# A change to a kernel

A Trainium2 kernel in raw Bass. Each change is traced through the code before it is run; then its result is given, and at the end why.

## The inputs

From the reference program:

~~~python
D_MODEL = 1024
BATCH = 1
SEQ = 256
DEPTH = 2
DEC_BATCH = 8
DEC_SEQ = 8
PAST_LEN = 2048
PAGE_SIZE = 128
N_META = 16
MIX_WIDTH = D_MODEL
POOL_WIDTH = MIX_WIDTH // 2
CONV_WIDTH = MIX_WIDTH - POOL_WIDTH
POOL_WINDOWS = (2, 4, 8, 16)
N_POOL_GROUPS = len(POOL_WINDOWS)
POOL_GROUP = POOL_WIDTH // N_POOL_GROUPS
POOL_BUF = max(POOL_WINDOWS) - 1
CONV_KERNEL = 31
CONV_BUF = CONV_KERNEL - 1
IN_COLS = POOL_WIDTH + 2 * CONV_WIDTH
D_FF = ((8 * D_MODEL // 3 + 255) // 256) * 256
N_EXPERTS = 8
TOP_K = 2
EXPERT_FF = 7 * D_MODEL // 2
N_DENSE = (DEPTH + 1) // 2
N_MOE = DEPTH // 2
RMS_EPS = 1e-6
LN_EPS = 1e-5
kernel_name = 'hybrid_pool_conformer_conv_decoder_step'
_drawn_inputs = setup_inputs
def setup_inputs(seed: int = 0) -> dict:
    key = jax.random.key(seed)
    ks = jax.random.split(key, 24)
    f32 = jnp.float32
    def nrm(k, shape, scale):
        return jax.random.normal(k, shape, f32) * scale
    return {
        'x_prompt': nrm(ks[0], (BATCH, SEQ, D_MODEL), 1.0),
        'x_sample': nrm(ks[1], (DEC_BATCH, DEC_SEQ, D_MODEL), 1.0),
        'state_pool': nrm(ks[2], (DEPTH, DEC_BATCH, POOL_BUF, POOL_WIDTH), 1.0),
        'state_conv': nrm(ks[3], (DEPTH, DEC_BATCH, CONV_BUF, CONV_WIDTH), 0.5),
        'meta_tokens': nrm(ks[4], (N_META, D_MODEL), 1.0),
        'norm1_g': 1.0 + nrm(ks[5], (DEPTH, D_MODEL), 0.02),
        'w_in': nrm(ks[6], (DEPTH, D_MODEL, IN_COLS), D_MODEL ** -0.5),
        'pool_w': nrm(ks[7], (DEPTH, N_POOL_GROUPS, POOL_GROUP, POOL_GROUP), POOL_GROUP ** -0.5),
        'pool_scale': 1.0 + nrm(ks[8], (DEPTH, POOL_WIDTH), 0.02),
        'conv_dw_w': nrm(ks[9], (DEPTH, CONV_KERNEL, CONV_WIDTH), CONV_KERNEL ** -0.5),
        'conv_dw_b': nrm(ks[10], (DEPTH, CONV_WIDTH), 0.02),
        'conv_ln_g': 1.0 + nrm(ks[11], (DEPTH, CONV_WIDTH), 0.02),
        'conv_ln_b': nrm(ks[12], (DEPTH, CONV_WIDTH), 0.02),
        'conv_pw_w': nrm(ks[13], (DEPTH, CONV_WIDTH, CONV_WIDTH), CONV_WIDTH ** -0.5),
        'w_out': nrm(ks[14], (DEPTH, MIX_WIDTH, D_MODEL), MIX_WIDTH ** -0.5),
        'norm2_g': 1.0 + nrm(ks[15], (DEPTH, D_MODEL), 0.02),
        'ffn_w_gate': nrm(ks[16], (N_DENSE, D_MODEL, D_FF), D_MODEL ** -0.5),
        'ffn_w_up': nrm(ks[17], (N_DENSE, D_MODEL, D_FF), D_MODEL ** -0.5),
        'ffn_w_down': nrm(ks[18], (N_DENSE, D_FF, D_MODEL), D_FF ** -0.5),
        'router_w': nrm(ks[19], (N_MOE, D_MODEL, N_EXPERTS), D_MODEL ** -0.5),
        'moe_w_gate': nrm(ks[20], (N_MOE, N_EXPERTS, D_MODEL, EXPERT_FF), D_MODEL ** -0.5),
        'moe_w_up': nrm(ks[21], (N_MOE, N_EXPERTS, D_MODEL, EXPERT_FF), D_MODEL ** -0.5),
        'moe_w_down': nrm(ks[22], (N_MOE, N_EXPERTS, EXPERT_FF, D_MODEL), EXPERT_FF ** -0.5),
        'final_norm_g': 1.0 + nrm(ks[23], (D_MODEL,), 0.02),
    }
def setup_inputs(seed=0):
    import zlib
    import numpy as np
    out = dict(_drawn_inputs(seed))
    spreads = {}
    factors = {}
    for name, (base, spread) in spreads.items():
        noise = np.random.default_rng([zlib.crc32(name.encode()), seed]).standard_normal(out[name].shape)
        drawn = base * np.exp(spread * noise) if base else spread * noise
        out[name] = jnp.asarray(drawn.astype(out[name].dtype))
    for name, factor in factors.items():
        out[name] = (out[name] * factor).astype(out[name].dtype)
    return out
~~~

## The kernel

This version passes the check below. Parts that the changes do not touch are left out, as marked.

~~~python
from contextlib import ExitStack
import concourse.bass as bass
from concourse import mybir
F32 = mybir.dt.float32
F32R = mybir.dt.float32r
I32 = mybir.dt.int32
U32 = mybir.dt.uint32
ALU = mybir.AluOpType
ACT = mybir.ActivationFunctionType
AX_X = mybir.AxisListType.X
ds = bass.ds
P = 128
MM_BANKS = 6
# ... lines 14 to 17 left out
def hybrid_trunk(nc, x_prompt, x_sample, state_pool, state_conv, meta_tokens, norm1_g, w_in, pool_w,
# ... lines 19 to 22 left out
    SEQ, META = x_prompt.shape[1], meta_tokens.shape[0]
    DB, DS = x_sample.shape[0], x_sample.shape[1]
    L = w_in.shape[0]
    PW = state_pool.shape[3]
    CW = state_conv.shape[3]
    PB, CB = state_pool.shape[2], state_conv.shape[2]
    TAPS = conv_dw_w.shape[1]
# ... lines 30 to 32 left out
    KD = D // P
    TP = META + SEQ
    T = TP + DB * DS
    TT = T // 3
    KC = CW // P
    NG = PW // P
    NFT = FF // P
    WINDOWS = [2 << g for g in range(NG)]
    assert (L, KD, KC, NG, T % 3) == (2, 8, 4, 4, 0) and TT <= P
    PSEG, CSEG = PB + TP, CB + TP
# ... lines 43 to 56 stand in the diff
    N_GU = 2 * (FF // 256)
    DOWN_BASE = FFN_BASE + N_GU
    MIX_BASE = [0, DOWN_BASE + sum(len(x) for x in DOWN_PARTS)]
    MOE_BASE = MIX_BASE[1] + MIX_SLOTS
# ... lines 61 to 71 left out
    GROUP = {}
    def plan(*names):
        for name in names:
            GROUP[name] = len(GROUP)
    plan(*[("x", k) for k in range(KD)], ("params",))
# ... lines 77 to 85 stand in the diff
                plan(*[("htok", t, HALF_DONE.index(m)) for t in range(3)])
        plan(*[("state", l, i) for i in range(5)])
        if l == 0:
            plan(*[("gu", u, i) for u in range(FF // 256) for i in range(4)])
            plan(*[("down", m) for m in range(KD)])
    N_GROUPS = len(GROUP)
    with ExitStack() as ctx:
        def sem(name):
            return ctx.enter_context(nc.semaphore(name))
        def sb(name, shape, dt=F32, at=ctx):
            return at.enter_context(nc.sbuf_tensor(name, shape, dt))
# ... lines 97 to 102 left out
        before = sb("before", [P, P])
# ... lines 104 to 111 left out
        NG1, NG2, PSC, DWB, LNG, LNB = (0, KD), (16, KD), (32, NG), (40, KC), (48, KC), (56, KC)
        def col(l, which, k):
            c = which[0] + l * which[1] + k
            return params[:, c:c + 1]
# ... lines 116 to 121 left out
        x_hi = sb("x_hi", [P, KD, T], F32R, dense)
        x_lo = sb("x_lo", [P, KD, T], F32R, dense)
        rstd = sb("rstd", [P, T], F32, dense)
# ... lines 125 to 128 left out
        m_hi = sb("m_hi", [P, KD, T], F32R, mixer)
        m_lo = sb("m_lo", [P, KD, T], F32R, mixer)
        pool_ext = sb("pool_ext", [P, NG, PEXT], F32, mixer)
# ... lines 132 to 135 left out
        y_pool = sb("y_pool", [P, NG, T], F32, mixer)
# ... lines 137 to 192 left out
        ps = ctx.enter_context(nc.psum_tensor("ps", [P, 8, 512], F32))
# ... lines 194 to 197 left out
        hi_done, lo_done, w_used = sem("hi_done"), sem("lo_done"), sem("w_used")
        mm_done, evac = sem("mm_done"), sem("evac")
# ... lines 200 to 202 left out
        sq_ready, sums_done, sums_read = sem("sq_ready"), sem("sums_done"), sem("sums_read")
        ext_zero = sem("ext_zero")
        z_scaled, tanh_done, v_done = sem("z_scaled"), sem("tanh_done"), sem("v_done")
        pooled, pooled_hi, pooled_lo = sem("pooled"), sem("pooled_hi"), sem("pooled_lo")
        m_hi_done = sem("m_hi_done")
        e_hi_done, e_lo_done, y_ready = sem("e_hi_done"), sem("e_lo_done"), sem("y_ready")
        pool_lo_done = sem("pool_lo_done")
# ... lines 210 to 212 left out
        ln_scaled, ln_act, ln_lo = sem("ln_scaled"), sem("ln_act"), sem("ln_lo")
# ... lines 214 to 246 left out
        def samples(ap):
            return ap.rearrange("p (b t) -> p b t", b=DB)
# ... lines 249 to 256 left out
        def raw_slot(i):
            return raw[:, i % RAW, :]
        def blk(w, k0, nk, c0, nc_):
            return w[k0 * P:(k0 + nk) * P, c0:c0 + nc_].rearrange("(k p) n -> p k n", p=P), nk, nc_
# ... lines 261 to 272 stand in the diff
                        out.append(blk(ffn_w_up[0], 0, KD, 256 * u, 256))
                    for c, parts in enumerate(DOWN_PARTS):
                        k0 = 0
                        for nk in parts:
# ... lines 277 to 280 left out
        assert len(SLOTS) == MOE_BASE
        def slot_size(n):
            return SLOTS[n][1] * SLOTS[n][2]
        def is_diag(n):
# ... lines 285 to 291 stand in the diff
        def dense_used():
            out, n_w = [], 0
            for n in range(MOE_BASE):
                b = next(x for x in (MIX_BASE[1], FFN_BASE, 0) if n >= x)
                if b == FFN_BASE and n >= DOWN_BASE:
# ... lines 297 to 299 left out
                    else:
                        n_w += 1
                        out.append((w_used, n_w))
                elif b == FFN_BASE:
                    u, i = divmod(n - b, 2)
# ... lines 305 to 318 stand in the diff
        PASS_USED = [None] * ES
        for j in range(NJ):
            PASS_USED[gate_slot(j) + 1] = (g_done, NJ, j + 1)
            PASS_USED[up_slot(j) + 1] = (u_done, NJ, j + 1)
# ... lines 323 to 337 left out
        def split_hi_dense(act, n):
            r, hi, lo = parts(n, slot_size(n))
            if is_diag(n):
                act.wait_ge(hi_done, n)
                act.sem_inc(hi_done, 1)
# ... lines 343 to 355 left out
            nc.scalar.activation(hi, r, ACT.Copy).then_inc(hi_done, 1)
        def split_lo_dense(dve, n):
            r, hi, lo = parts(n, slot_size(n))
# ... lines 359 to 366 left out
        def split_hi_pass(act, p, i):
            n = MOE_BASE + i
            r, hi, _ = parts(n)
# ... lines 370 to 372 left out
        def split_lo_pass(dve, p, i):
            r, hi, lo = parts(MOE_BASE + i)
# ... lines 375 to 378 left out
        def _(sp):
# ... lines 380 to 390 left out
            def load_expert(p, e):
                for j in range(NJ):
# ... lines 393 to 396 left out
                    for i, w, half, jj in todo:
# ... lines 398 to 404 left out
                        else:
                            src = we[:, 4 * half * P:4 * (half + 1) * P, 512 * jj:512 * (jj + 1)]
                            src = src.rearrange("a (k p) n -> p (a k) n", p=P)
# ... lines 408 to 427 left out
        def _(pool):
            step = [0]
            def link(ins):
                step[0] += 1
                ins.then_inc(pool_step, 1)
                pool.wait_ge(pool_step, step[0])
# ... lines 434 to 447 left out
            def squares(i):
                if i:
                    pool.wait_ge(sums_done, SUMS[("norm", i - 1)] + 1)
                for k in range(KD):
                    pool.wait_ge(evac, h_group(i, k))
# ... lines 453 to 458 left out
            def diagonals(l, k):
                n = MIX_BASE[l] + S_DIAG + k
                (_, _, c, a), taps, _ = SLOTS[n]
                if k == 0:
                    pool.wait_ge(tap_hi_done, 1)
                wait_used_dense(pool, n - SPLIT)
                at = (l * KC + c) * TAPS + a
                nc.gpsimd.tensor_tensor(
                    w_hi[:, n % SPLIT, 0:taps * P].rearrange("p (k n) -> p k n", k=taps),
                    ident[:].unsqueeze(1).broadcast_to([P, taps, P]),
                    tap_hi[:, at:at + taps].bitcast(F32).unsqueeze(2).broadcast_to([P, taps, P]), ALU.mult
                ).then_inc(diag_hi_done, 1)
            def mixer_layer(l):
# ... lines 472 to 477 left out
                squares(2 * l)
                if l == 0:
                    pool.wait_ge(evac, GROUP[("params",)] + 1)
# ... lines 481 to 490 stand in the diff
                        dst = win_sum[:, s % 2, :]
                        lo = 2 * shift - 1
                        link(nc.gpsimd.tensor_tensor(dst[:, lo:PEXT], src[:, lo:PEXT],
                                                     src[:, lo - shift:PEXT - shift], ALU.add))
                        src, shift = dst, 2 * shift
                    mean, win = win_sum[:, (g + 1) % 2, :], WINDOWS[g]
                    link(nc.gpsimd.tensor_scalar(mean[:, PB:PEXT], src[:, PB:PEXT], 1.0 / win, 0.0,
                                                 ALU.mult, ALU.add))
                    link(nc.gpsimd.tensor_tensor(mean[:, PB:PB + win - 1], src[:, PB:PB + win - 1],
                                                 inv_cnt[:, 0:win - 1], ALU.mult))
                    link(nc.gpsimd.tensor_tensor(y_pool[:, g, 0:TP], mean[:, PB:PSEG], pool_ext[:, g, PB:PSEG],
                                                 ALU.subtract))
                    link(nc.gpsimd.tensor_tensor(samples(y_pool[:, g, TP:T])[:, :, 0:DS],
# ... lines 504 to 513 stand in the diff
                                               samples(pool_ext[:, g, PSEG:PEXT])[:, :, DS:PS1]))
                    link(nc.gpsimd.tensor_copy(samples(y[:, g, 0:DB * CB]),
                                               samples(conv_ext[:, g, CSEG:CEXT])[:, :, DS:CS1]))
                pool.sem_inc(packed, 1)
                if l == 0:
                    squares(1)
                else:
                    pool.wait_ge(mm_done, GROUP[("pw", 1, KC - 1)] + 1)
                    for i, g in enumerate((norm2_g[1:2, :], final_norm_g.rearrange("(a d) -> a d", a=1))):
                        pool.dma_start(gb[:, i, :], g.broadcast_to([TT, D])
                                       ).then_inc(gb_landed, 16)
                    pool.wait_ge(gb_landed, 32)
                    pool.wait_ge(gb_landed, 32)
                    for t in range(3):
                        pool.wait_ge(hn_sq, 6)
                        nc.gpsimd.tensor_tensor(hn[:, t, :], yt[:, t, :], gb[:, 0, :], ALU.mult).then_inc(hn_done, 1)
                for i, (dst, rows) in enumerate(state_dsts(l)):
                    pool.wait_ge(evac, GROUP[("state", l, i)] + 1)
# ... lines 532 to 584 left out
        def split_hi_gu(act, i, s):
            r, hi, _ = parts(FFN_BASE + s)
            act.wait_ge(landed[(FFN_BASE + s) % RAW], i * 16 + loads(FFN_BASE + s))
            act.wait_ge(mm_done, i * 12 + (GU0 + 2 * (s - SPLIT + 1)))
            nc.scalar.activation(hi, r, ACT.Copy).then_inc(hi_done, 1)
        def split_lo_gu(dve, i, s):
            r, hi, lo = parts(FFN_BASE + s)
            dve.wait_ge(hi_done, i * 6 + (FFN_BASE + s + 1))
            nc.vector.tensor_tensor(lo, r, hi.bitcast(F32), ALU.subtract).then_inc(lo_done, 1)
        @block.scalar
        def _(act):
            split_to, split_at = splitter(act, split_hi_dense)
# ... lines 597 to 603 left out
            def x_hi_parts(i, l, which, ks=range(KD)):
                for k in ks:
                    if k == 0:
                        act.wait_ge(evac, max(h_group(i, 0), GROUP[("params",)] + 1))
                    act.wait_ge(evac, h_group(i, k))
                    nc.scalar.activation(x_hi[:, k, :], h[:, k, :], ACT.Copy, scale=col(l, which, k)
                                         ).then_inc(x_hi_done, 1)
            def mixer_layer(l):
                b = MIX_BASE[l]
                if l == 0:
# ... lines 614 to 620 stand in the diff
                        nc.scalar.activation(z[:, 2 + i, :], z[:, 2 + i, :], ACT.Tanh, scale=0.5
                                             ).then_inc(tanh_done, 1)
                    act.wait_ge(ext_zero, l + 1)
                    for q, c in enumerate(PE_TILES):
                        if c // 2 == half:
                            act.wait_ge(v_done, 8 * l + 2 * c + 1)
                            nc.scalar.activation(e_hi[:, q, :], conv_ext[:, c, 0:CSEG], ACT.Copy
# ... lines 628 to 650 stand in the diff
                    nc.scalar.activation(z[:, c, :], y[:, c, :], ACT.Silu, scale=col(l, LNG, c), bias=col(l, LNB, c)
# ... lines 652 to 663 stand in the diff
            mixer_layer(0)
            def gate_up(i, uu, split):
                u = i * 3 + uu
                split(2 * uu + 2)
# ... lines 668 to 694 left out
            token_squares([(t, i) for i in (0, 1) for t in range(3)],
                          lambda t, i: act.wait_ge(evac, GROUP[("htok", t, i)] + 1), hn_sq)
            act.wait_ge(evac, GROUP[("state", 1, 0)])
            for i, (_, rows) in enumerate(state_dsts(1)):
                q = GROUP[("state", 1, i)]
                act.wait_ge(mm_done, q + 1)
                nc.scalar.activation(state_io[0:rows, i, :], ps[0:rows, q % MM_BANKS, :], ACT.Copy).then_inc(evac, 1)
# ... lines 702 to 753 left out
        def _(dve):
            split_to, split_at = splitter(dve, split_lo_dense)
            step = [0]
            def link(ins):
                step[0] += 1
                ins.then_inc(dve_step, 1)
                dve.wait_ge(dve_step, step[0])
            def bank(name):
                return ps[:, GROUP[name] % MM_BANKS, :]
            def made(name):
                dve.wait_ge(mm_done, GROUP[name] + 1)
# ... lines 765 to 799 left out
            def mixer_layer(l):
                b = MIX_BASE[l]
                def conv(chains, taps):
                    for j in taps:
                        for c, pr in chains:
                            if pr:
                                src, dst = conv_ext[:, c, j:j + TP], y[:, c, 0:TP]
                            else:
                                src = samples(conv_ext[:, c, CSEG:CEXT])[:, :, j:j + DS]
                                dst = samples(y[:, c, TP:T])
                            if j == (PE_TAPS[-1] if pr and c == PE_TILES[-1] else 0):
                                ins = nc.vector.tensor_scalar(dst, src, tap(l, c, j), col(l, DWB, c), ALU.mult, ALU.add)
                            else:
                                dve.wait_ge(conv_step, conv_n[0] - len(chains) + 1)
                                ins = nc.vector.scalar_tensor_tensor(dst, src, tap(l, c, j), dst, ALU.mult, ALU.add)
                            ins.then_inc(conv_step, 1)
                            conv_n[0] += 1
                OWN = [(DVE_TILE, True), (DVE_TILE, False), (PE_TILES[0], False)]
# ... lines 818 to 831 left out
                for half in (0, 1):
# ... lines 833 to 836 left out
                    for i in (0, 1):
                        g = ("win", l, 2 * WIN_ORDER[s0] + i)
                        made(g)
                        nc.vector.scalar_tensor_tensor(z[:, i, :], bank(g)[:, 0:T], 0.5, rstd[:], ALU.mult, ALU.mult
                                                       ).then_inc(evac, 1)
# ... lines 842 to 844 left out
                    for i in (0, 1):
# ... lines 846 to 849 left out
                        dve.sem_inc(evac, 1)
                    if half == 0:
# ... lines 852 to 855 left out
                        ).then_inc(evac, 1)
                        for i in (0, 1):
# ... lines 858 to 861 left out
                            ).then_inc(evac, 1)
                        dve.wait_ge(ext_zero, l + 1)
                    for i in (0, 1):
                        c = 2 * half + i
                        dve.wait_ge(tanh_done, KC * l + c + 1)
# ... lines 867 to 871 left out
                    dve.wait_ge(v_done, 8 * l + 4 * (half + 1))
                    dve.wait_ge(evac, GROUP[("past_conv", l, 1)] + 1)
                    for q, c in enumerate(PE_TILES):
                        if c // 2 == half:
# ... lines 876 to 890 stand in the diff
                        link(nc.vector.tensor_tensor(y[:, c, 0:TP], bank(("conv", l, c))[:, 0:TP], y[:, c, 0:TP], ALU.add))
                    else:
                        link(nc.vector.tensor_scalar(y[:, c, 0:TP], bank(("conv", l, c))[:, 0:TP], col(l, DWB, c), None,
                                                     ALU.add))
                    dve.sem_inc(evac, 1)
                    dve.sem_inc(y_ready, 1)
                if l == 0:
# ... lines 898 to 927 stand in the diff
                                                   ).then_inc(ln_centred, 1)
                dve.wait_ge(ln_centred, KC * (l + 1))
                dve.sem_inc(sums_read, 1)
                for c in (0, 2):
                    dve.wait_ge(ln_sq, KC * l + c + 2)
# ... lines 933 to 959 stand in the diff
                        made(("wout", l, m))
                        nc.vector.tensor_tensor(h[:, m, :], h[:, m, :], bank(("wout", l, m))[:, 0:T], ALU.add
                                                ).then_inc(evac, 1)
                    if l == 1 and m in HALF_DONE:
                        i = HALF_DONE.index(m)
                        for t in range(3):
                            made(("htok", t, i))
# ... lines 967 to 980 stand in the diff
            def gate_up(i, uu, split):
                u = i * 3 + uu
                split(2 * uu + 2)
                for x in (0, 1):
                    dve.wait_ge(mm_done, u * 4 + (GU0 + x + 1))
                    nc.vector.tensor_tensor(gs[:, x, :], gu_bank(uu, x), rstd[:], ALU.mult).then_inc(gate_scaled, 1)
                dve.wait_ge(gate_scaled, u * 2 + 2)
                dve.sem_inc(evac, 2)
                split(2 * uu + 3)
                for x in (0, 1):
                    dve.wait_ge(mm_done, u * 4 + (GU0 + x + 3))
                    nc.vector.tensor_tensor(us[:, x, :], gu_bank(uu, 2 + x), rstd[:], ALU.mult).then_inc(evac, 1)
                dve.wait_ge(evac, u * 4 + (GU0 + 4))
# ... lines 994 to 1008 left out
            for c, ks in enumerate(DOWN_PARTS):
# ... lines 1010 to 1014 left out
                for i in (0, 1):
# ... lines 1016 to 1018 left out
                    nc.vector.tensor_tensor(hh, hh, bank(name)[:, 0:T], ALU.add).then_inc(evac, 1)
# ... lines 1020 to 1158 left out
        def _(pe):
            def bank(name):
                return ps[:, GROUP[name] % MM_BANKS, :]
            def group(name):
                q = GROUP[name]
                if q >= MM_BANKS:
                    pe.wait_ge(evac, q - MM_BANKS + 1)
                return ps[:, q % MM_BANKS, :]
            def mm3(out, a_hi, a_lo, b_hi, b_lo, start, stop):
                nc.tensor.matmul(out, a_hi, b_hi, start=start, stop=False)
                nc.tensor.matmul(out, a_hi, b_lo, start=False, stop=False)
                return nc.tensor.matmul(out, a_lo, b_hi, start=False, stop=stop)
            def dense_slot(n, ncol):
                size = slot_size(n)
                _, hi, lo = parts(n, size)
                return (x.rearrange("p (k n) -> p k n", n=ncol) for x in (hi, lo))
# ... lines 1175 to 1182 left out
            def token_sums(name, x, ready, count):
                if SUMS[name]:
                    pe.wait_ge(sums_read, SUMS[name])
                pe.wait_ge(ready, count)
# ... lines 1187 to 1189 left out
                ins.then_inc(sums_done, 1)
            def spread(name, n):
                pe.wait_ge(sums_read, SUMS[name])
                pe.wait_ge(factors_done, n)
                nc.tensor.matmul(SUM_BANK, ones[0:TT, :], spread_in, start=True, stop=True).then_inc(sums_done, 1)
            pe.wait_ge(consts, 1)
            pe.wait_ge(x_landed, 16 * len(PIECES))
            for k in range(KD):
# ... lines 1198 to 1200 left out
                ins.then_inc(mm_done, 1)
# ... lines 1202 to 1208 left out
            ins.then_inc(mm_done, 1)
            def project(name_of, n, i, ncol, k_ready):
                out = group(name_of)
                hi, lo = dense_slot(n, ncol)
                nk = slot_size(n) // ncol
                for k in range(nk):
                    if k_ready:
                        k_ready(k)
                    cols = slice(P * i, P * (i + 1))
                    ins = mm3(out[:, 0:T], hi[:, k, cols], lo[:, k, cols], x_hi[:, k, :], x_lo[:, k, :],
                              k == 0, k == nk - 1)
                ins.then_inc(mm_done, 1)
            def split_ready(n):
# ... lines 1222 to 1232 stand in the diff
                spread(("spread norm", 2 * l), 2 * l + 1)
                pe.wait_ge(past_landed, 16 * 3 * (l + 1))
                n_rows = DB * PB
                out = group(("past_pool", l))
# ... lines 1237 to 1239 left out
                ins.then_inc(mm_done, 1)
                for i in (0, 1):
# ... lines 1242 to 1248 left out
                    ins.then_inc(mm_done, 1)
                for s in range(2, S_DIAG):
                    w_in_slot(s)
                def mean_of(c):
                    pe.wait_ge(y_ready, KC * l + Y_ORDER.index(c) + 1)
                    return nc.tensor.matmul(SUM_BANK, ones[:], y[:, c, :], start=(c == Y_ORDER[0]), stop=(c == Y_ORDER[-1]))
                diag_taps = sum(PE_TAPS) * l
                for q, c in enumerate(PE_TILES):
                    out = group(("conv", l, c))
                    pe.wait_ge(e_lo_done, len(PE_TILES) * l + q + 1)
                    for k, (first, end) in enumerate(DIAG_PARTS[q]):
                        n = b + S_DIAG + 2 * q + k
                        pe.wait_ge(diag_hi_done, N_DIAG * l + 2 * q + k + 1)
                        diag_taps += end - first
                        pe.wait_ge(diag_lo_done, diag_taps)
                        hi, lo = dense_slot(n, P)
                        for j in range(first, end):
                            ins = mm3(out[:, 0:TP], hi[:, j - first, :], lo[:, j - first, :], e_hi[:, q, j:j + TP],
                                      e_lo[:, q, j:j + TP], j == 0, j == PE_TAPS[q] - 1)
                        ins.then_inc(mm_done if k else w_used, 1)
                    if q == 1:
# ... lines 1270 to 1286 stand in the diff
                        pe.wait_ge(rwg_done, KD)
                        pe.wait_ge(sums_read, SUMS[("spread var", 1)] + 1)
                    for t in range(3):
# ... lines 1290 to 1316 stand in the diff
                            logits(k)
                    if l == 1 and m in HALF_DONE:
                        i = HALF_DONE.index(m)
                        if m == KD - 1:
                            pe.wait_ge(evac, GROUP[("wout", 1, KD - 1)] + 1)
                        for t in range(3):
# ... lines 1323 to 1326 left out
                            ins.then_inc(mm_done, 1)
# ... lines 1328 to 1336 left out
                for i, (_, rows) in enumerate(state_dsts(l)):
# ... lines 1338 to 1340 left out
                    ins.then_inc(mm_done, 1)
# ... lines 1342 to 1344 left out
            def gate_up(i, uu):
                u = i * 3 + uu
                for s in (0, 1):
                    pe.wait_ge(lo_done, u * 2 + (FFN_BASE + s + 1))
                    hi, lo = dense_slot(FFN_BASE + 2 * uu + s, 256)
                    for x in (0, 1):
                        pe.wait_ge(evac, u * 4 + (GU0 + 2 * s + x - MM_BANKS + 1))
                        for k in range(KD):
                            cols = slice(P * x, P * (x + 1))
# ... lines 1354 to 1362 left out
            for c, ks in enumerate(DOWN_PARTS):
                outs = [group(("down", 2 * c + i)) for i in (0, 1)]
                k0 = 0
                for part, nk in enumerate(ks):
                    split_ready(n)
                    hi, lo = dense_slot(n, 256)
                    pe.wait_ge(f_lo_done, min(k0 + nk, NFT))
                    for i in (0, 1):
                        for k in range(nk):
                            cols = slice(P * i, P * (i + 1))
# ... lines 1373 to 1476 left out
def kernel(**inputs):
# ... lines 1478 to 1483 left out
    for name in _INS:
        a = _np.ascontiguousarray(inputs[name])
        arrays[f"in_{name}_dram"] = a
        args.append(nc.dram_tensor(f"in_{name}_dram", a.shape, _mybir.dt.from_np(a.dtype), kind="ExternalInput").ap())
# ... lines 1488 to 1492 left out
    for i, shape in enumerate(outs):
        args.append(nc.dram_tensor(f"out_{i}_dram", tuple(shape), _mybir.dt.float32, kind="ExternalOutput").ap())
# ... lines 1495 to 1497 left out
~~~

## The check

Each version is built for the chip and then run in the instruction-level simulator with its race detector on. The run must end, and the outputs must be finite and agree with the reference within bounds. A version can fail by a data race, a semaphore race, a deadlock, NaN or inf, wrong values, a read of memory that it has not written, or a refusal by the build. The simulator fills memory that was never written with NaN and refuses most reads of bytes that still belong to an earlier tile.

## Change 1, to the kernel above

~~~diff
--- before.py
+++ after.py
@@ -43,14 +43,16 @@
     PS1, CS1 = PB + DS, CB + DS
     PEXT, CEXT = PSEG + DB * PS1, CSEG + DB * CS1
     HB = DB // 2
-    WIN_ORDER = [2, 4, 3, 5, 0, 1]
+    WIN_ORDER = [2, 4, 3, 5, 1, 0]
+    POOL_ORDER = (2, 3, 0, 1)
     PE_TILES, DVE_TILE = (0, 2, 3), 1
     Y_ORDER = (1, 0, 2, 3)
     DIAG_TAPS = SLOT // P
-    PE_TAPS = (TAPS, TAPS, TAPS - 6)
+    PE_TAPS = (TAPS, TAPS, TAPS - 3)
     DIAG_PARTS = [[(0, DIAG_TAPS), (DIAG_TAPS, n)] for n in PE_TAPS]
     N_DIAG = 2 * len(PE_TILES)
-    S_DIAG, S_POOL_W, S_PW, S_OUT = 6, 6 + N_DIAG, 8 + N_DIAG, [(9 if i else 7) + N_DIAG + max(i - 1, 0) for i in range(4)]
+    S_DIAG, S_LATE = 5, 5 + N_DIAG
+    S_POOL_W, S_PW, S_OUT = S_LATE + 1, S_LATE + 2, S_LATE + 3
     MIX_SLOTS = 12 + N_DIAG
     DOWN_PARTS = [[6, 6, 5, 5], [6, 6, 5, 5], [8, 8, 6], [8, 8, 6]]
     FFN_BASE = MIX_SLOTS
@@ -77,9 +79,10 @@
     for l in range(L):
         plan(*[("win", l, 2 * s + i) for s in WIN_ORDER[:2] for i in (0, 1)])
         plan(("past_pool", l), ("past_conv", l, 0), ("past_conv", l, 1))
-        plan(*[("win", l, 2 * s + i) for s in WIN_ORDER[2:] for i in (0, 1)])
+        plan(*[("win", l, 2 * s + i) for s in WIN_ORDER[2:5] for i in (0, 1)])
         plan(*[("conv", l, c) for c in PE_TILES])
-        plan(*[("pool", l, g) for g in range(NG)], *[("pw", l, m) for m in range(KC)])
+        plan(*[("pool", l, g) for g in POOL_ORDER[:2]], *[("win", l, g) for g in (0, 1)])
+        plan(*[("pw", l, m) for m in range(KC)], *[("pool", l, g) for g in POOL_ORDER[2:]])
         for m in range(KD):
             plan(("wout", l, m))
             if l == 1 and m in HALF_DONE:
@@ -261,12 +264,12 @@
         def dense_slots():
             out = []
             for l in range(L):
-                out += [blk(w_in[l], 0, KD, 256 * s, 256) for s in WIN_ORDER]
+                out += [blk(w_in[l], 0, KD, 256 * s, 256) for s in WIN_ORDER[:5]]
                 out += [(("diag", l, c, a), z - a, P) for c, halves in zip(PE_TILES, DIAG_PARTS) for a, z in halves]
+                out.append(blk(w_in[l], 0, KD, 256 * WIN_ORDER[5], 256))
                 out.append((pool_w[l].rearrange("g p n -> p g n"), NG, P))
-                out.append(blk(w_out[l], 0, KD, 0, 256))
                 out.append(blk(conv_pw_w[l], 0, KC, 0, CW))
-                out += [blk(w_out[l], 0, KD, 256 * s, 256) for s in range(1, 4)]
+                out += [blk(w_out[l], 0, KD, 256 * s, 256) for s in range(4)]
                 if l == 0:
                     for u in range(FF // 256):
                         out.append(blk(ffn_w_gate[0], 0, KD, 256 * u, 256))
@@ -285,7 +288,11 @@
             return n < MOE_BASE and isinstance(SLOTS[n][0], tuple)
         def loads(n):
             return 16 * sum(not is_diag(m) for m in range(n % RAW, n + 1, RAW))
-        POOL_LOW = [MIX_BASE[l] + i for l in range(L) for i in (S_OUT[0], S_PW)]
+        POOL_LOW = [MIX_BASE[l] + i for l in range(L) for i in (S_LATE, S_PW)]
+        def pooled_at(g):
+            k, hi, lo = (4 + g, x_hi, x_lo) if g in POOL_ORDER[2:] else (g - 2, m_hi, m_lo)
+            return hi[:, k, :], lo[:, k, :]
+        M_ORDER = (*POOL_ORDER[:2], *range(NG, KD), *POOL_ORDER[2:])
         DIAG = {MIX_BASE[l] + S_DIAG + k: (l, k) for l in range(L) for k in range(N_DIAG)}
         def parts(n, size=SLOT):
             return raw[:, n % RAW, 0:size], w_hi[:, n % SPLIT, 0:size], w_lo[:, n % SPLIT, 0:size]
@@ -305,14 +312,15 @@
                     out.append((mm_done, GROUP[("gu", u, 2 * i + 1)] + 1))
                 else:
                     l, i = MIX_BASE.index(b), n - b
-                    if S_DIAG <= i < S_POOL_W and (i - S_DIAG) % 2 == 0:
+                    if S_DIAG <= i < S_LATE and (i - S_DIAG) % 2 == 0:
                         n_w += 1
                         out.append((w_used, n_w))
                         continue
                     last = (("win", l, 2 * WIN_ORDER[i] + 1) if i < S_DIAG else
-                            ("conv", l, PE_TILES[(i - S_DIAG) // 2]) if i < S_POOL_W else
-                            ("pool", l, NG - 1) if i == S_POOL_W else
-                            ("pw", l, KC - 1) if i == S_PW else ("wout", l, 2 * S_OUT.index(i) + 1))
+                            ("conv", l, PE_TILES[(i - S_DIAG) // 2]) if i < S_LATE else
+                            ("win", l, 2 * WIN_ORDER[5] + 1) if i == S_LATE else
+                            ("pool", l, POOL_ORDER[-1]) if i == S_POOL_W else
+                            ("pw", l, KC - 1) if i == S_PW else ("wout", l, 2 * (i - S_OUT) + 1))
                     out.append((mm_done, GROUP[last] + 1))
             return out, n_w
         DENSE_USED, W_BASE = dense_used()
@@ -481,10 +489,16 @@
                 link(nc.gpsimd.memset(pool_ext[:, :, 0:PB], 0.0))
                 link(nc.gpsimd.memset(conv_ext[:, :, 0:CB], 0.0))
                 pool.sem_inc(ext_zero, 1)
-                for k in range(N_DIAG - NG):
-                    diagonals(l, k)
-                for g in range(NG):
-                    diagonals(l, N_DIAG - NG + g)
+                def low(n):
+                    r, hi, lo = parts(n, slot_size(n))
+                    pool.wait_ge(hi_done, n + 1)
+                    nc.gpsimd.tensor_tensor(lo, r, hi.bitcast(F32), ALU.subtract).then_inc(pool_lo_done, 1)
+                for g in POOL_ORDER:
+                    for k in {2: (0, 1, 2), 3: (3, 4), 0: (5,), 1: ()}[g]:
+                        diagonals(l, k)
+                    if g == POOL_ORDER[2]:
+                        low(POOL_LOW[2 * l])
+                        low(POOL_LOW[2 * l + 1])
                     pool.wait_ge(evac, GROUP[("win", l, g)] + 1)
                     src, shift = pool_ext[:, g, :], 1
                     for s in range(g + 1):
@@ -504,10 +518,6 @@
                                                  samples(mean[:, PSEG:PEXT])[:, :, PB:PS1],
                                                  samples(pool_ext[:, g, PSEG:PEXT])[:, :, PB:PS1], ALU.subtract))
                     pool.sem_inc(pooled, 1)
-                for n in POOL_LOW[2 * l:2 * l + 2]:
-                    r, hi, lo = parts(n, slot_size(n))
-                    pool.wait_ge(hi_done, n + 1)
-                    nc.gpsimd.tensor_tensor(lo, r, hi.bitcast(F32), ALU.subtract).then_inc(pool_lo_done, 1)
                 pool.wait_ge(ln_lo, KC * (l + 1))
                 for g in range(NG):
                     link(nc.gpsimd.tensor_copy(samples(z[:, g, 0:DB * PB]),
@@ -614,7 +624,7 @@
                     x_hi_parts(0, 0, NG1)
                 split_to(b + 2)
                 for half in (0, 1):
-                    split_to(b + 3 + 2 * half)
+                    split_to(b + 3 + half)
                     for i in (0, 1):
                         c = 2 * half + i
                         act.wait_ge(z_scaled, KC * l + c + 1)
@@ -628,23 +638,25 @@
                                                  ).then_inc(e_hi_done, 1)
                 if l == 0:
                     nc.scalar.activation(tap_hi[:], params[:, 64:], ACT.Copy).then_inc(tap_hi_done, 1)
-                for g in range(NG):
-                    split_to(b + S_DIAG + N_DIAG - NG + min(g + 1, NG - 1))
-                    if g == 0:
-                        act.wait_ge(mm_done, GROUP[("win", l, 2 * WIN_ORDER[-1] + 1)] + 1)
-                    if g == NG - 1:
-                        split_to(b + S_POOL_W)
-                    act.wait_ge(pooled, NG * l + g + 1)
-                    nc.scalar.activation(x_hi[:, 4 + g, :], y_pool[:, g, :], ACT.Copy).then_inc(pooled_hi, 1)
+                def pooled_high(g):
+                    q = POOL_ORDER.index(g)
+                    act.wait_ge(pooled, NG * l + q + 1)
+                    nc.scalar.activation(pooled_at(g)[0], y_pool[:, g, :], ACT.Copy).then_inc(pooled_hi, 1)
+                def m_high(name, k, scale):
+                    act.wait_ge(mm_done, GROUP[name] + 1)
+                    nc.scalar.activation(m_hi[:, k, :], ps[:, GROUP[name] % MM_BANKS, 0:T], ACT.Copy, scale=scale
+                                         ).then_inc(m_hi_done, 1)
+                split_to(b + S_DIAG + 3)
+                pooled_high(POOL_ORDER[0])
+                split_to(b + S_DIAG + 5)
+                pooled_high(POOL_ORDER[1])
+                split_to(b + S_PW)
+                for g in POOL_ORDER[:2]:
+                    m_high(("pool", l, g), g, col(l, PSC, g))
                 for c in range(KC):
                     act.wait_ge(ln_centred, KC * l + c + 1)
                     nc.scalar.activation(z[:, c, :], y[:, c, :], ACT.Square).then_inc(ln_sq, 1)
-                split_to(b + S_OUT[0])
-                for g in range(NG):
-                    act.wait_ge(mm_done, GROUP[("pool", l, g)] + 1)
-                    nc.scalar.activation(m_hi[:, g, :], ps[:, GROUP[("pool", l, g)] % MM_BANKS, 0:T], ACT.Copy,
-                                         scale=col(l, PSC, g)).then_inc(m_hi_done, 1)
-                split_to(b + S_PW + 1)
+                act.wait_ge(mm_done, GROUP[("win", l, 2 * WIN_ORDER[-1] + 1)] + 1)
                 for c in range(KC):
                     act.wait_ge(ln_scaled, KC * l + c + 1)
                     step[0] += 1
@@ -652,12 +664,16 @@
                                          ).then_inc(act_step, 1)
                     act.wait_ge(act_step, step[0])
                     nc.scalar.activation(x_hi[:, c, :], z[:, c, :], ACT.Copy).then_inc(ln_act, 1)
+                split_to(b + S_OUT)
+                pooled_high(POOL_ORDER[2])
                 for m in range(KC):
-                    act.wait_ge(mm_done, GROUP[("pw", l, m)] + 1)
-                    nc.scalar.activation(m_hi[:, NG + m, :], ps[:, GROUP[("pw", l, m)] % MM_BANKS, 0:T], ACT.Copy
-                                         ).then_inc(m_hi_done, 1)
+                    if m == KC - 1:
+                        pooled_high(POOL_ORDER[3])
+                    m_high(("pw", l, m), NG + m, 1.0)
+                for g in POOL_ORDER[2:]:
+                    m_high(("pool", l, g), g, col(l, PSC, g))
                 for s in range(4):
-                    split_to(b + S_PW + 2 + s)
+                    split_to(b + S_OUT + 1 + s)
                     if l == 0:
                         x_hi_parts(1, 0, NG2, (2 * s, 2 * s + 1))
             split_to(0)
@@ -876,15 +892,14 @@
                             dve.wait_ge(e_hi_done, len(PE_TILES) * l + q + 1)
                             nc.vector.tensor_tensor(e_lo[:, q, :], conv_ext[:, c, 0:CSEG], e_hi[:, q, :].bitcast(F32),
                                                     ALU.subtract).then_inc(e_lo_done, 1)
-                def pool_in(s):
-                    for i in (0, 1):
-                        g = 2 * WIN_ORDER[s] + i
-                        made(("win", l, g))
-                        link(nc.vector.tensor_tensor(pool_ext[:, g, PB:PSEG], bank(("win", l, g))[:, 0:TP],
-                                                     rstd[:, 0:TP], ALU.mult))
-                        nc.vector.tensor_tensor(samples(pool_ext[:, g, PSEG:PEXT])[:, :, PB:PS1],
-                                                samples(bank(("win", l, g))[:, TP:T]), samples(rstd[:, TP:T]),
-                                                ALU.mult).then_inc(evac, 1)
+                def pool_in(s, i):
+                    g = 2 * WIN_ORDER[s] + i
+                    made(("win", l, g))
+                    link(nc.vector.tensor_tensor(pool_ext[:, g, PB:PSEG], bank(("win", l, g))[:, 0:TP],
+                                                 rstd[:, 0:TP], ALU.mult))
+                    nc.vector.tensor_tensor(samples(pool_ext[:, g, PSEG:PEXT])[:, :, PB:PS1],
+                                            samples(bank(("win", l, g))[:, TP:T]), samples(rstd[:, TP:T]),
+                                            ALU.mult).then_inc(evac, 1)
                 def conv_from_pe(c):
                     made(("conv", l, c))
                     if c == PE_TILES[-1]:
@@ -898,30 +913,34 @@
                     dve.wait_ge(tap_hi_done, 1)
                     nc.vector.tensor_tensor(tap_lo[:], params[:, 64:], tap_hi[:].bitcast(F32), ALU.subtract
                                             ).then_inc(tap_lo_done, 1)
-                for p in (4, 5):
-                    split_to(b + p + 2)
-                    conv(OWN, range(4 * p - 8, 4 * p - 4))
-                    pool_in(p)
-                conv(OWN, range(16, TAPS))
+                split_to(b + S_DIAG + 1)
+                conv(OWN, range(8, 12))
+                for i in (0, 1):
+                    pool_in(4, i)
+                conv(OWN, range(12, TAPS))
                 dve.wait_ge(conv_step, conv_n[0])
                 dve.sem_inc(y_ready, 1)
-                split_to(b + S_POOL_W - 1)
+                split_to(b + S_LATE - 1)
                 conv_from_pe(PE_TILES[0])
                 def pooled_low(g):
-                    dve.wait_ge(pooled_hi, NG * l + g + 1)
-                    nc.vector.tensor_tensor(x_lo[:, 4 + g, :], y_pool[:, g, :], x_hi[:, 4 + g, :].bitcast(F32),
-                                            ALU.subtract).then_inc(pooled_lo, 1)
+                    hi, lo = pooled_at(g)
+                    dve.wait_ge(pooled_hi, NG * l + POOL_ORDER.index(g) + 1)
+                    nc.vector.tensor_tensor(lo, y_pool[:, g, :], hi.bitcast(F32), ALU.subtract).then_inc(pooled_lo, 1)
+                def m_low(name, k, scale=None):
+                    dve.wait_ge(m_hi_done, KD * l + M_ORDER.index(k) + 1)
+                    src, hi = bank(name)[:, 0:T], m_hi[:, k, :].bitcast(F32)
+                    ins = (nc.vector.tensor_tensor(m_lo[:, k, :], src, hi, ALU.subtract) if scale is None else
+                           nc.vector.scalar_tensor_tensor(m_lo[:, k, :], src, scale, hi, ALU.mult, ALU.subtract))
+                    ins.then_inc(evac, 1)
                 conv(OTHERS, range(PE_TAPS[-1]))
                 dve.wait_ge(conv_step, conv_n[0])
-                for g in (0, 1):
+                for g in POOL_ORDER[:2]:
                     pooled_low(g)
                 conv(OTHERS + [(PE_TILES[-1], True)], range(PE_TAPS[-1], TAPS))
                 dve.wait_ge(conv_step, conv_n[0])
                 conv_from_pe(PE_TILES[1])
                 conv_from_pe(PE_TILES[2])
-                pooled_low(2)
                 split_to(b + S_POOL_W)
-                pooled_low(3)
                 dve.wait_ge(sums_done, SUMS[("mean", l)] + 1)
                 for c in range(KC):
                     nc.vector.scalar_tensor_tensor(y[:, c, :], SUM_BANK, -1.0 / CW, y[:, c, :], ALU.mult, ALU.add
@@ -933,27 +952,29 @@
                     nc.vector.tensor_tensor(z[:, c, :], z[:, c, :], z[:, c + 1, :], ALU.add).then_inc(sq_pair, 1)
                 dve.wait_ge(sq_pair, 2 * l + 2)
                 nc.vector.tensor_tensor(z[:, 0, :], z[:, 0, :], z[:, 2, :], ALU.add).then_inc(sq_sum, 1)
+                for g in POOL_ORDER[:2]:
+                    m_low(("pool", l, g), g, col(l, PSC, g))
                 rstd_by_token(("var", l), CW, 1e-5)
-                for g in range(NG):
-                    dve.wait_ge(m_hi_done, KD * l + g + 1)
-                    nc.vector.scalar_tensor_tensor(m_lo[:, g, :], bank(("pool", l, g))[:, 0:T], col(l, PSC, g),
-                                                   m_hi[:, g, :].bitcast(F32), ALU.mult, ALU.subtract).then_inc(evac, 1)
-                split_to(b + S_OUT[0])
+                pool_in(5, 0)
+                split_to(b + S_PW)
                 dve.wait_ge(sums_done, SUMS[("spread var", l)] + 1)
                 for c in range(KC):
                     nc.vector.tensor_tensor(y[:, c, :], y[:, c, :], SUM_BANK, ALU.mult).then_inc(ln_scaled, 1)
-                split_to(b + S_PW)
+                pool_in(5, 1)
                 for c in range(KC):
                     dve.wait_ge(ln_act, KC * l + c + 1)
                     nc.vector.tensor_tensor(x_lo[:, c, :], z[:, c, :], x_hi[:, c, :].bitcast(F32), ALU.subtract
                                             ).then_inc(ln_lo, 1)
                 dve.sem_inc(sums_read, 1)
-                split_to(b + S_PW + 1)
+                split_to(b + S_OUT)
+                pooled_low(POOL_ORDER[2])
                 for m in range(KC):
-                    name = ("pw", l, m)
-                    dve.wait_ge(m_hi_done, KD * l + NG + m + 1)
-                    nc.vector.tensor_tensor(m_lo[:, NG + m, :], bank(name)[:, 0:T], m_hi[:, NG + m, :].bitcast(F32),
-                                            ALU.subtract).then_inc(evac, 1)
+                    if m == KC - 1:
+                        pooled_low(POOL_ORDER[3])
+                    m_low(("pw", l, m), NG + m)
+                for g in POOL_ORDER[2:]:
+                    m_low(("pool", l, g), g, col(l, PSC, g))
+                split_to(b + S_OUT + 1)
                 for s in range(4):
                     for i in (0, 1):
                         m = 2 * s + i
@@ -967,14 +988,14 @@
                             nc.vector.tensor_copy(yt[:, t, 512 * i:512 * (i + 1)], bank(("htok", t, i))[0:TT, :]
                                                   ).then_inc(evac, 1)
                     if s < 3:
-                        split_to(b + S_PW + 2 + s)
+                        split_to(b + S_OUT + 2 + s)
                     if l == 0:
                         x_lo_parts(1, 0, NG2, (2 * s, 2 * s + 1))
                 if l == 0:
                     for i, (_, rows) in enumerate(state_dsts(0)):
                         made(("state", 0, i))
                         nc.vector.tensor_copy(state_io[0:rows, i, :], bank(("state", 0, i))[0:rows, :]).then_inc(evac, 1)
-                split_to(b + S_PW + 5)
+                split_to(b + S_OUT + 5)
             conv_n = [0]
             mixer_layer(0)
             rstd_from_sum(("norm", 1), D, 1e-6)
@@ -1222,11 +1243,12 @@
                 pe.wait_ge(lo_done, n + 1)
             def mixer_layer(l):
                 b = MIX_BASE[l]
-                def w_in_slot(s):
-                    split_ready(b + s)
-                    for i in (0, 1):
+                def w_in_slot(s, halves=(0, 1)):
+                    n = b + (s if s < S_DIAG else S_LATE)
+                    split_ready(n)
+                    for i in halves:
                         ready = (lambda k: pe.wait_ge(x_lo_done, KD * 2 * l + k + 1)) if s == 0 and i == 0 else None
-                        project(("win", l, 2 * WIN_ORDER[s] + i), b + s, i, 256, ready)
+                        project(("win", l, 2 * WIN_ORDER[s] + i), n, i, 256, ready)
                 w_in_slot(0)
                 token_sums(("norm", 2 * l), sqs, sq_ready, 2 * l + 1)
                 w_in_slot(1)
@@ -1270,17 +1292,27 @@
                         pe.wait_ge(sums_read, SUMS[("mean", l)])
                         mean_of(Y_ORDER[0])
                         mean_of(Y_ORDER[1])
-                mean_of(Y_ORDER[2])
-                mean_of(Y_ORDER[3]).then_inc(sums_done, 1)
-                split_ready(b + S_POOL_W)
-                for g in range(NG):
+                def pool_map(g):
                     out = group(("pool", l, g))
                     hi, lo = dense_slot(b + S_POOL_W, P)
-                    pe.wait_ge(pooled_lo, NG * l + g + 1)
-                    mm3(out[:, 0:T], hi[:, g, :], lo[:, g, :], x_hi[:, 4 + g, :], x_lo[:, 4 + g, :], True, True
-                        ).then_inc(mm_done, 1)
+                    pe.wait_ge(pooled_lo, NG * l + POOL_ORDER.index(g) + 1)
+                    x = pooled_at(g)
+                    mm3(out[:, 0:T], hi[:, g, :], lo[:, g, :], x[0], x[1], True, True).then_inc(mm_done, 1)
+                mean_of(Y_ORDER[2])
+                split_ready(b + S_POOL_W)
+                for g in POOL_ORDER[:2]:
+                    pool_map(g)
+                mean_of(Y_ORDER[3]).then_inc(sums_done, 1)
+                w_in_slot(5, (0,))
                 token_sums(("var", l), z[:, 0, :], sq_sum, l + 1)
+                w_in_slot(5, (1,))
                 spread(("spread var", l), 2 * l + 2)
+                split_ready(b + S_PW)
+                for m in range(KC):
+                    ready = (lambda k: pe.wait_ge(ln_lo, KC * l + k + 1)) if m == 0 else None
+                    project(("pw", l, m), b + S_PW, m, CW, ready)
+                for g in POOL_ORDER[2:]:
+                    pool_map(g)
                 def logits(k):
                     pe.wait_ge(evac, GROUP[("wout", 1, k)] + 1)
                     if k == 0:
@@ -1290,27 +1322,18 @@
                         ins = nc.tensor.matmul(ps[0:TT, 6, NE * t:NE * (t + 1)], h[:, k, TT * t:TT * (t + 1)],
                                                rwg[:, k, :], start=(k == 0 and t == 0), stop=(k == KD - 1 and t == 2))
                     return ins
-                def w_out_tile(s, i, ks):
-                    out = group(("wout", l, 2 * s + i))
-                    hi, lo = dense_slot(b + S_OUT[s], 256)
-                    for k in ks:
-                        if s == 0:
-                            pe.wait_ge(evac, GROUP[("pool", l, k) if k < NG else ("pw", l, k - NG)] + 1)
-                        cols = slice(P * i, P * (i + 1))
-                        ins = mm3(out[:, 0:T], hi[:, k, cols], lo[:, k, cols], m_hi[:, k, :], m_lo[:, k, :],
-                                  k == 0, k == KD - 1)
-                    return ins
-                split_ready(b + S_OUT[0])
-                for i in (0, 1):
-                    w_out_tile(0, i, range(NG))
-                split_ready(b + S_PW)
-                for m in range(KC):
-                    ready = (lambda k: pe.wait_ge(ln_lo, KC * l + k + 1)) if m == 0 else None
-                    project(("pw", l, m), b + S_PW, m, CW, ready)
                 for s in range(4):
-                    split_ready(b + S_OUT[s])
+                    split_ready(b + S_OUT + s)
+                    hi, lo = dense_slot(b + S_OUT + s, 256)
                     for i in (0, 1):
-                        w_out_tile(s, i, range(0 if s else NG, KD)).then_inc(mm_done, 1)
+                        out = group(("wout", l, 2 * s + i))
+                        for k in M_ORDER:
+                            if s == 0 and i == 0:
+                                pe.wait_ge(evac, GROUP[("pool", l, k) if k < NG else ("pw", l, k - NG)] + 1)
+                            cols = slice(P * i, P * (i + 1))
+                            ins = mm3(out[:, 0:T], hi[:, k, cols], lo[:, k, cols], m_hi[:, k, :], m_lo[:, k, :],
+                                      k == M_ORDER[0], k == M_ORDER[-1])
+                        ins.then_inc(mm_done, 1)
                     m = 2 * s + 1
                     if l == 1 and s:
                         for k in (m - 3, m - 2):
~~~

### Trace

1. Hunks in order.
- Constants: `WIN_ORDER` ends 1, 0; `POOL_ORDER` is new; `PE_TAPS[2]` is 28; diagonals move to slots 5 to 10. The late `w_in` slot is 11, `S_POOL_W` 12, `S_PW` 13, `S_OUT` 14 to 17.
- `plan`: banks for pool, win, pw reordered. `dense_slots`: weights reordered too.
- `POOL_LOW`, `pooled_at`, `M_ORDER`: pool inputs 2 and 3 go through `m_hi`/`m_lo` rows 0 and 1.
- `dense_used`: new last readers.
- Pool: diagonals spread over windows, `low` moved before window 0.
- ACT: `split_to` limits, `pooled_high`, `m_high` order.
- DVE: `pool_in` by half, `m_low`, `split_to` limits.
- PE: `pool_map`, halves of slot 5, pw before the other pool maps, `wout` in one pass.

2. Group positions within a layer: win4, 5, 8, 9 at 0 to 3; past groups 4 to 6; win6, 7, 10, 11, 2, 3 at 7 to 12; conv 13 to 15; pool2, pool3 at 16, 17; win0, win1 at 18, 19; pw 20 to 23; pool0, pool1 at 24, 25; wout from 26. PE issues in that order. DVE evacuates `pool_in(4,*)`, three convs, `m_low` pool2 and pool3, `pool_in(5,0)`, `pool_in(5,1)`, pw, pool0, pool1, wout: the same order. `group` for pw0 asks for evac 15, which conv2 gives; wout0 asks for 21, which pw0 gives. The ring agrees.

3. Do the pool inputs in `m_hi[0]` survive long enough? `pool_map(2)` reads rows 0. Row 0 is overwritten by `m_high(("pool", l, 0), 0, ...)`, after `act.wait_ge(mm_done, GROUP[name] + 1)` for position 24, beyond pool2's 16. Row 1 follows pool1 likewise. `m_low` waits on `m_hi_done`, counted 2, 3, 4 to 7, 0, 1, which is `M_ORDER`. Closed by that mm_done wait.

4. Are `x_hi` rows overwritten while win1 still reads them? ACT waits `mm_done` for win1 before Silu and before `x_hi[:, c, :]`; DVE runs `pool_in(5, 1)`, with `made`, before writing `x_lo`. Pool 0 and 1 use rows 4 and 5 after that. `wout` starts at `M_ORDER[0]`, stops at `M_ORDER[-1]`, and waits evac for each k on its first tile. Sound.

5. What does `split_to(n)` include? The body is left out, but `split_to(0)` opens ACT's work, and the old DVE waited on pool results after `split_to(b + S_POOL_W)`, with nothing else making slot 12's low half. An exclusive bound would have hung the passing code. The bound is inclusive.

6. Does DVE make pool_w's low part before PE needs it? `split_to(b + S_POOL_W)` covers slot 12 before the wait on the mean. PE's `split_ready(b + S_POOL_W)` precedes the last `mean_of`, and neither needs the other first. ACT's `split_to(b + S_PW)` makes hi 11, 12, 13 after the two early pooled inputs. Pool's `low` on 11 and 13 waits `hi_done` only, so window 0 can follow. No cycle appears here. DVE splits hidden at lines 833 to 836 cannot be checked against the moved diagonals.

7. Diagonals and taps: keys 2, 3, 0 give k = 0, 1, 2, then 3, 4, then 5; PE consumes them in that order. `DIAG_PARTS[2]` becomes (0,16),(16,28) if SLOT is 2048, and DVE adds taps 28 to 30 on tile 3. `OWN` taps run 8 to 11, then 12 to 30. Window scratch alternates with linked waits, whatever the order of g. Nothing is lost.

8. How far do the two split engines get in layer 0? Old ACT: `split_to(b + S_PW + 2 + s)` with S_PW 14 gave 16, 17, 18, 19. New ACT: `split_to(b + S_OUT + 1 + s)` with S_OUT 14 gives 15, 16, 17, 18. DVE ends with `split_to(b + S_OUT + 5)` = 19 as before. FFN_BASE is 18, so ACT stops after feed-forward slot s = 0, DVE after s = 1. Slot 19, the first up weight, has no hi split in the mixer.

9. Does ACT catch up later? The hunk ends at `split_to(0)` on old line 663; `mixer_layer(0)` and `gate_up` follow. `gate_up` opens with `split(2 * uu + 2)`, s = 2 at first, then s = 3. `split_hi_gu(act, i, s)` processes exactly slot s, counts with `i * 16` and `i * 12`, and reads no splitter position. The choice of `split` is in lines 668 to 694, left out. A first trip through `split_to` would catch up; the printed `split_hi_gu`, whose waits fit i = 0, points to a loop that starts at s = 2 and skips slot 19.

10. Follow the skip. After slots 0 to 18, `hi_done` is 19. DVE finishes the state copies and enters the low split of slot 19, which should wait for `hi_done` 20 as `split_lo_gu` waits n + 1. ACT's s = 2 waits `landed` of slot 20's ring entry and `mm_done` at GU0 (reachable), writes slot 20's hi and raises `hi_done` to 20. DVE is released by the wrong slot. It then reads `raw` of slot 19, whose DMA completion is on another `landed` semaphore that nobody waited on for this load; if RAW is 6, which `i * 16` for six slots a trip implies, that is entry 1, last waited on for slot 13. The Trainium skill's DMA page says a DMA's data is known to have landed once the full increment has been waited for, and that placing both DMAs on the same queue is not a substitute for that wait. So no wait on that load's own semaphore stands between the DMA write and the DVE read. `w_hi` there holds an older slot.

11. Afterwards, DVE's own s = 2 wants `hi_done` 21, which only ACT's s = 3 supplies. If ACT waits for `gate_scaled` between its two splits, both stop for ever; those ACT lines are left out. If not, PE multiplies stale `w_hi`, and ACT's layer-1 diagonal `act.wait_ge(hi_done, n)` is one short. The hang, or the wrong values, comes after the read in step 10.

12. In layer 1 the bound 18 goes past the last mixer slot, 17, so only layer 0 suffers.

13. Weighing: bank order, aliases and pool maps hold. The shortened ACT bound is the fault, and it depends on the hidden `split` being `split_hi_gu` on the first trip. The unordered read of slot 19's raw weights should be met first; a hang is the next likeliest outcome.

Verdict before the run: it fails with a data race (chance of passing: 23 in 100).

### Result

The version deadlocked.

~~~text
DeadlockException: Deadlock detected!
simulate(): machine quiescent with 8 timeline(s) still parked — deadlock:
  Core 0: ACT waits for DVE, DVE waits for ACT.
  The program has branches, so an instruction said to be still to come may never run.
  Core 0: ACT is stuck at I-1717 (Activation, kernel.py:686): gate_scaled (Sem147) is 0 and must be >= 1. DVE I-3445 (TensorTensor, kernel.py:1007) would add 1, but comes 2 instructions after I-3437, where DVE is stuck; 9 more instructions would add to it.
  Core 0: DVE is stuck at I-3437 (TensorTensor, kernel.py:603): hi_done (Sem106) is 20 and must be >= 21. ACT I-1709 (Activation, kernel.py:599) adds 1 on each pass of its loop, and ACT is stuck in that loop at I-1717; 123 more instructions would add to it.
  Core 0: PE is stuck at I-10175 (FusedRegOps, just before kernel.py:1189): lo_done (Sem107) is 20 and must be >= 21. DVE I-3437 (TensorTensor, kernel.py:603) would add 1, but DVE is stuck at it; 123 more instructions would add to it.
  Core 0: SP is stuck at I-93 (DMACopy, kernel.py:398): lo_done (Sem107) is 20 and must be >= 21. DVE I-3437 (TensorTensor, kernel.py:603) would add 1, but DVE is stuck at it; 123 more instructions would add to it.
  Core 0: PL is stuck at I-1026 (TensorTensor, kernel.py:462): evac (Sem110) is 48 and must be >= 93. DVE I-3455 (EventSemaphore, just before kernel.py:603) would add 2, but comes 6 instructions after I-3437, where DVE is stuck; 67 more instructions would add to it
~~~

## Trying a fix

Steps 8, 9 and 11 hold: ACT's `split_to(b + S_OUT + 1 + s)` omits slot 19, so `hi_done` is 20, one below DVE's 21, while ACT waits for `gate_scaled`. A repair must supply that hi split before `gate_up`; its bound is the place, since DVE already reaches 19.

~~~diff
--- before.py
+++ after.py
@@ -674,5 +674,5 @@
                     m_high(("pool", l, g), g, col(l, PSC, g))
                 for s in range(4):
-                    split_to(b + S_OUT + 1 + s)
+                    split_to(b + S_OUT + 2 + s)
                     if l == 0:
                         x_hi_parts(1, 0, NG2, (2 * s, 2 * s + 1))
~~~

With `S_OUT` 14 the ACT bounds become 16 to 19, as in the passing kernel, so both engines enter `gate_up` after slot 19 and `hi_done` can reach 21. Slot 16's hi split now precedes the first `x_hi_parts`; its likely ring waits concern slots whose readers do not need that work. The rest of the dense part and layer 1 have not yet run with the new order, so a hidden second fault is the main risk. Chance of passing: 80 in 100.

The patched version failed with a data race.

~~~text
RaceCondition: Single-core race (core 0)
WRITE(gb) without proper synchronization with prior op READ(x_hi) which is PE instruction #3111, but this WRITE is only synchronized with PE instructions through #3108. The current op is SDMA packets on SWDGE queue 0 (qPoolDynamic) engines 0,1,2,3,4,5,6,7,8,9,10,11,12,13,14,15 (#12 on engine 0).
Prior Instruction I-7939 :  PE Matmult out=[dt.float32@ps_set+2048:[[4096, 128], [1, 336]]] in=[dt.float32r@x_hi_set+1344:[[2688, 128], [1, 336]], dt.float32r@w_lo_set:[[6144, 128], [1, 128]]] start_tensor_calc=False stop_tensor_calc=True tile_size=(128, 128) tile_position=(0, 0)  update:S[mm_done]++1
[cut]
~~~

### A second try, on top of the first

The first fault is gone; the run now reaches layer 1 and shows one that it hid. The `WRITE(gb)` is Pool's `dma_start` into `gb`, which waits only for `mm_done` of `("pw", 1, KC - 1)`. The prior read is at `x_hi_set+1344`, row 4 of 336 columns, and at bank 4 of `ps`: group 124 modulo 6, `("pool", 1, 0)`. Synchronization reaches #3108; its three matmuls end at #3111. The change moved `pool_map` for `POOL_ORDER[2:]` behind the pw groups, so pw is no longer the last reader of `x_hi` before `gb` overwrites it. The repair must wait for the last pool group: its `mm_done` also covers row 5 and, through `pooled_lo`, DVE's reads. The message is cut after the prior instruction.

~~~diff
--- before.py
+++ after.py
@@ -529,5 +529,5 @@
                     squares(1)
                 else:
-                    pool.wait_ge(mm_done, GROUP[("pw", 1, KC - 1)] + 1)
+                    pool.wait_ge(mm_done, GROUP[("pool", 1, POOL_ORDER[-1])] + 1)
                     for i, g in enumerate((norm2_g[1:2, :], final_norm_g.rearrange("(a d) -> a d", a=1))):
                         pool.dma_start(gb[:, i, :], g.broadcast_to([TT, D])
~~~

The new wait is two `mm_done` counts later and follows every projection and pool map that reads `x_hi` in layer 1. It closes no cycle: by then Pool has raised `pooled` four times and made both low halves, and PE's last pool map needs nothing later from Pool. The risk left is in omitted lines that may reuse mixer or `x_hi` storage under another pw-based wait, and in the mixture of experts, which has not been reached. Chance of passing: 76 in 100.

The patched version passed the check.

The run confirms both edits together: slot 19's high half is made and `gb` is loaded after the last pool map; the patched version was not run on a chip. The patch cures both faults. It keeps the change's order and puts the `gb` loads behind the last two pool maps. The message shows the need for the first of them, which reads row 4; whether `gb` also lies over row 5 is in lines left out. The second edit was not tested alone. The printed code shows no other place to mend.

## Why change 1 failed

The deciding rule for the first fault is in the code: `hi_done` is one running count for all splits, and each wait counts every earlier one. In the kernel before the change, ACT's last bound, `S_PW + 2 + s` with `S_PW` 14, reached slot 19, where DVE's last bound also ended.

For the second fault, storage whose last reader is another engine's instruction may be overwritten only after a wait that covers that reader. PE raises `mm_done` in program order, so a wait for one group covers the earlier groups and none behind it. Before the change all four pool maps stood ahead of the pw groups, and Pool's wait for the last pw group covered them.

A chip would hang on the first fault too, since the same waits stay unmet; PE has likely already multiplied slot 19 with a stale `w_hi`. With only the first fault mended, the DMA into `gb` could replace `x_hi` values before a pool map has read them, and give wrong values.

The trace in hindsight. Steps 8 and 9 reached the cause of the stop, and step 11 described the hang. Step 13 went wrong: "The unordered read of slot 19's raw weights should be met first". It ranked a possible race above the stop that came. Its "bank order, aliases and pool maps hold" was false: steps 3 and 4 followed the writes of ACT and DVE, but none followed Pool's wait on `("pw", 1, KC - 1)` when two pool maps moved behind it. The run after the first try stopped there.

Step 11 made the hang depend on where ACT waits for `gate_scaled`. Its remark on the layer-1 diagonal wait was stronger, since that count is absolute and ACT itself supplies the increments. Unless lines left out make up the missing one, a stop follows even if ACT runs freely through the feed-forward loop.

Step 10's race is not named by any run. By the DMA page, the read would be unordered if nothing waited for the load's completion, or for that of a later load on the same queue and engines. But DVE's low split of slot 19 ran in the failing version with no race reported; whether `split_lo_dense` waits for the load is in lines left out. In the patched version ACT splits slot 19 itself and the counts no longer slip.

To carry over. When slot offsets are renumbered, compute the last slot each engine's split loop reaches and compare it with the first slot of the loop that follows. If an absolute count stays one short for good, forecast the hang above a race that only may be seen. When groups are reordered, check again each wait that stands for the last reader of storage about to be overwritten.
